# A change to a kernel

A Trainium2 kernel in raw Bass. Each change is traced through the code before it is run; then its result is given, and at the end why.

## The inputs

From the reference program:

~~~python
D_MODEL = 1024
BATCH = 1
SEQ = 512
DEPTH = 2
CHUNK = 64
N_META = 16
EPS = 1e-6
NEG = -1e30
D_FF = 2816
MIX_A = D_MODEL // 2
CONV_W = 3
B_HEADS = 8
B_KV_HEADS = 2
B_GROUP = B_HEADS // B_KV_HEADS
B_HEAD_DIM = 64
WINDOW = 128
WINDOW_CHUNKS = WINDOW // CHUNK
N_BUCKETS = 32
MAX_DIST = 128
POOL_WIDTH = D_MODEL // 2
POOL_GROUPS = 4
POOL_GROUP_DIM = POOL_WIDTH // POOL_GROUPS
POOL_WINDOWS = (2, 4, 8, 16)
M_HEADS = 4
M_HEAD_DIM = 128
M_WIDTH = M_HEADS * M_HEAD_DIM
N_EVEN = (DEPTH + 1) // 2
N_ODD = DEPTH // 2
EV_IN = 3 * MIX_A + B_HEADS * B_HEAD_DIM + 2 * B_KV_HEADS * B_HEAD_DIM
EV_CAT = MIX_A + B_HEADS * B_HEAD_DIM
OD_IN = POOL_WIDTH + 4 * M_WIDTH + 2 * M_HEADS
OD_CAT = POOL_WIDTH + M_WIDTH
kernel_name = 'hybrid_conv_swa_pool_mlstm_macaron'
_drawn_inputs = setup_inputs
def setup_inputs(seed: int = 0) -> dict:
    key = jax.random.key(seed)
    ks = jax.random.split(key, 17)
    f32 = jnp.float32
    def nrm(k, shape, s):
        return jax.random.normal(k, shape, f32) * s
    x = nrm(ks[0], (BATCH, SEQ, D_MODEL), 1.0)
    meta_tokens = nrm(ks[1], (N_META, D_MODEL), 1.0)
    rel_bias = nrm(ks[2], (N_BUCKETS, B_HEADS), 0.3)
    norm_gains = 1.0 + nrm(ks[3], (DEPTH, 3, D_MODEL), 0.02)
    final_norm = 1.0 + nrm(ks[4], (D_MODEL,), 0.02)
    ffn_w_gate = nrm(ks[5], (DEPTH, 2, D_MODEL, D_FF), D_MODEL ** -0.5)
    ffn_w_up = nrm(ks[6], (DEPTH, 2, D_MODEL, D_FF), D_MODEL ** -0.5)
    ffn_w_down = nrm(ks[7], (DEPTH, 2, D_FF, D_MODEL), D_FF ** -0.5)
    ev_w_in = nrm(ks[8], (N_EVEN, D_MODEL, EV_IN), D_MODEL ** -0.5)
    ev_conv_w = nrm(ks[9], (N_EVEN, CONV_W, MIX_A), CONV_W ** -0.5)
    ev_sinks = nrm(ks[10], (N_EVEN, B_HEADS), 0.5)
    ev_w_out = nrm(ks[11], (N_EVEN, EV_CAT, D_MODEL), EV_CAT ** -0.5)
    od_w_in = nrm(ks[12], (N_ODD, D_MODEL, OD_IN), D_MODEL ** -0.5)
    f_bias = jnp.broadcast_to(jnp.linspace(3.0, 6.0, M_HEADS, dtype=f32), (N_ODD, M_HEADS))
    od_b_gates = jnp.concatenate([jnp.zeros((N_ODD, M_HEADS), f32), f_bias], axis=-1) \
        + nrm(ks[13], (N_ODD, 2 * M_HEADS), 0.1)
    od_pool_w = nrm(ks[14], (N_ODD, POOL_GROUPS, POOL_GROUP_DIM, POOL_GROUP_DIM), POOL_GROUP_DIM ** -0.5)
    od_pool_scale = 0.5 + nrm(ks[15], (N_ODD, POOL_WIDTH), 0.05)
    od_w_out = nrm(ks[16], (N_ODD, OD_CAT, D_MODEL), OD_CAT ** -0.5)
    return {'x': x, 'meta_tokens': meta_tokens, 'rel_bias': rel_bias, 'norm_gains': norm_gains,
            'final_norm': final_norm, 'ffn_w_gate': ffn_w_gate, 'ffn_w_up': ffn_w_up, 'ffn_w_down': ffn_w_down,
            'ev_w_in': ev_w_in, 'ev_conv_w': ev_conv_w, 'ev_sinks': ev_sinks, 'ev_w_out': ev_w_out,
            'od_w_in': od_w_in, 'od_b_gates': od_b_gates, 'od_pool_w': od_pool_w,
            'od_pool_scale': od_pool_scale, 'od_w_out': od_w_out}
def setup_inputs(seed=0):
    import zlib
    import numpy as np
    out = dict(_drawn_inputs(seed))
    spreads = {}
    factors = {'final_norm': 2.871, 'ev_sinks': 8.0, 'od_pool_scale': 3.196}
    for name, (base, spread) in spreads.items():
        noise = np.random.default_rng([zlib.crc32(name.encode()), seed]).standard_normal(out[name].shape)
        drawn = base * np.exp(spread * noise) if base else spread * noise
        out[name] = __import__('jax').numpy.asarray(drawn.astype(out[name].dtype))
    for name, factor in factors.items():
        out[name] = (out[name] * factor).astype(out[name].dtype)
    return out
~~~

## The kernel

This version passes the check below. Parts that the changes do not touch are left out, as marked.

~~~python
import concourse.bass as bass
from concourse import mybir
from contextlib import ExitStack
F32 = mybir.dt.float32
F32R = mybir.dt.float32r
ALU = mybir.AluOpType
ACT = mybir.ActivationFunctionType
AX = mybir.AxisListType
P = 128
D_MODEL = 1024
D_FF = 2816
N_META = 16
SEQ = 512
L = N_META + SEQ
# ... lines 15 to 17 left out
FT = D_FF // P
HALF = L // 2
BACK = 256
FRONT = L - BACK
RING = 4
CW = 8 * P
# ... lines 24 to 26 left out
PASS_F0 = (0, 10)
PASS_F = (10, 12)
# ... lines 29 to 33 left out
B11, B12, T1, B21, B22, T3, T2, T4 = range(8)
HIGH_AT = {B11: 0, T1: 1, B22: 2, T3: 3, T2: 4, T4: 5}
# ... lines 36 to 41 left out
CHUNK, TILE, COUNT = {}, {}, {}
_n = _t = 0
for _name, _chunks, _tiles in RING_STAGES:
    CHUNK[_name], TILE[_name], COUNT[_name] = _n, _t, _chunks
    _n, _t = _n + _chunks, _t + _tiles
CHUNKS, TILES = _n, _t
GROUP, PASS_OF = {}, {}
_n = 0
for _q in range(4):
    for _p in range(2):
        _count = (PASS_F[_p] - (STD_F if (_q, _p) == (0, 0) else 0)) // 2
        GROUP[_q, _p] = (_n, _count)
        for _g in range(_n, _n + _count):
            PASS_OF[_g] = (_q, _p)
        _n += _count
def down_name(q, p):
    return f"ffn{q}" + "ab"[p]
def group_f(g):
    q, p = PASS_OF[g]
    return PASS_F0[p] + (STD_F if (q, p) == (0, 0) else 0) + 2 * (g - GROUP[q, p][0])
def raw_slot(kind, g):
# ... lines 63 to 68 stand in the diff
    return RING_FORMS.index("s1" if leads(g) and kind == "s3" else kind)
def form_slot(kind, g):
    if kind == "a11":
        return 4
    if kind == ("s1" if leads(g) else "s3"):
        return 5
    return (CHUNK[down_name(*PASS_OF[g])] + ring_place(kind, g)) % RING
RAW_COUNT, RAW_BEFORE = {}, {}
_held, _loads = {}, [0] * RING
def _placed(key, slot):
    RAW_BEFORE[key] = _held.get(slot)
    _loads[slot] += 1
    RAW_COUNT[key] = 16 * _loads[slot]
    _held[slot] = key
for _name, _chunks, _tiles in RING_STAGES:
    if _name[:3] == "ffn" and _name[4] in "ab":
        _first, _count = GROUP[int(_name[3]), "ab".index(_name[4])]
# ... lines 86 to 97 left out
def tiles_before(tile, slot=None):
    slot = acc_slot(tile) if slot is None else slot
# ... lines 100 to 105 left out
MH = 4
# ... lines 107 to 124 left out
def trunk(nc, x_dram, gains, w_gu, w_dn, ev_in, ev_out, od_in, od_out, conv_w, sinks, rel_bias, gate_b, pool_w,
          pool_scale, ident_in, onehot_in, causal_in, sel_in, out):
    table_dram = nc.dram_tensor("bias_table", [P, 8, TABLE], F32, kind="Internal").ap()
    with ExitStack() as ctx:
        def sb(name, shape, dt=F32):
            return ctx.enter_context(nc.sbuf_tensor(name, shape, dt))
# ... lines 131 to 137 stand in the diff
        wl = sb("wl", [P, 6, CW], F32R)
# ... lines 139 to 150 stand in the diff
        causal = sb("causal", [P, P])
        g_sb = sb("g_sb", [P, 7 * KT])
        ones = sb("ones", [P, P])
        ident = sb("ident", [P, P])
        rb_far = sb("rb_far", [P, 8])
        sink_sb = sb("sink_sb", [P, 8])
        conv_sb = sb("conv_sb", [P, 12])
        pools_sb = sb("pools_sb", [P, 4])
        gateb_sb = sb("gateb_sb", [P, 1])
        root_warm = sb("root_warm", [P, 16])
        eps_sb = sb("eps_sb", [P, 1])
        row = L * 4
        ff_at = (nc.sbuf_base + 31) // 32 * 32
        ff = sb("ff", [P, 8, 4, HALF])
        hs_at = (nc.sbuf_base + 31) // 32 * 32
        hs = sb("hs", [P, PASS_F[1], 2, L], F32R)
        fh_at = (nc.sbuf_base + 31) // 32 * 32
        fh = sb("fh", [P, 6, 4, HALF], F32R)
        fh_end = fh_at + 6 * 4 * HALF * 4
        fl = nc.alloc_sbuf_tensor_at("fl", [P, 8, 4, HALF], F32R, offset=ff_at)
# ... lines 171 to 233 left out
        cols = od0("cols", [P, 8, MH])
# ... lines 235 to 242 left out
        psum = ctx.enter_context(nc.psum_tensor("psum", [P, 8, 512], F32))
# ... lines 244 to 246 left out
        raw_in = [sem(f"raw_in{j}") for j in range(RING)]
        table_out, bias_in, odd_in, stored = sem("table_out"), sem("bias_in"), sem("odd_in"), sem("stored")
        ones_set = sem("ones_set")
        table_done, table_ready = sem("table_done"), sem("table_ready")
        wh_ready, wl_ready, chunk_done = sem("wh_ready"), sem("wl_ready"), sem("chunk_done")
        acc_free = sem("acc_free")
# ... lines 253 to 256 left out
        silu_ready, hh_ready, hl_ready = sem("silu_ready"), sem("hh_ready"), sem("hl_ready")
# ... lines 258 to 280 left out
        p1_done, p2_done, p3_done, p4_done = sem("p1_done"), sem("p2_done"), sem("p3_done"), sem("p4_done")
        p5_done, p6_done, p7_done = sem("p5_done"), sem("p6_done"), sem("p7_done")
        p1_copied, u_copied, p7_out, u_out = sem("p1_copied"), sem("u_copied"), sem("p7_out"), sem("u_out")
        c22_out, a_out, c21_out, b_scaled, b_up = sem("c22_out"), sem("a_out"), sem("c21_out"), sem("b_scaled"), sem("b_up")
        silu_a, silu_b, high_a, high_b = sem("silu_a"), sem("silu_b"), sem("high_a"), sem("high_b")
        xg_ready, t1_ready, t2_ready, t_ready = sem("xg_ready"), sem("t1_ready"), sem("t2_ready"), sem("t_ready")
        first_high, others_high, t1_negative = sem("first_high"), sem("others_high"), sem("t1_negative")
# ... lines 288 to 293 stand in the diff
        def halves(ap2d, real):
            return (ap2d[:, N_META:L] if real else ap2d[:, 0:L]).rearrange("p (h t) -> p h t", h=2)
        def width(real):
            return BACK if real else HALF
        def std_product(f):
            return up2 if f == STD_F - 1 else up[:, :]
        def acc(slot, real=False):
            return psum[:, 2 * slot, 0:SEQ] if real else psum[:, 2 * slot:2 * slot + 2, 0:HALF]
        def parts(slot, real=False):
            if real:
                return [(psum[:, 2 * slot, 0:SEQ], slice(N_META, L))]
            return [(psum[:, 2 * slot + j, 0:HALF], slice(HALF * j, HALF * (j + 1))) for j in range(2)]
# ... lines 306 to 308 left out
            return psum[:, 2 * slot + 1, BACK * part:BACK * (part + 1)]
        def f32(ap):
            return ap.bitcast(F32)
        def ss_part(part):
# ... lines 313 to 318 stand in the diff
            return name == "od_out" or name[:4] == "ffn3"
        def store(queue, first, count, a, b):
            dst = out[first:first + count, :, a - N_META:b - N_META].rearrange("m p t -> p m t")
            queue.dma_start(dst, x[:, first:first + count, a:b]).then_inc(stored, 16)
        @block.sync
        def _(sp):
            def freed(key):
# ... lines 326 to 328 left out
                if before in RAW_COUNT and not isinstance(before, tuple):
                    sp.wait_ge(wl_ready, before + 1)
# ... lines 331 to 334 left out
                elif kind == "a21":
                    sp.wait_ge(s3_low if leads(g) else s1_low, g + 1)
                elif kind == "a22":
                    sp.wait_ge(a22_low, g + 1)
                else:
                    sp.wait_ge(s4_sum, g + 1)
                    sp.wait_ge(p2_done, 2 * g + 2)
            def load(n, src, cols=CW):
                slot = n % RING
                freed(n)
                sp.dma_start(raw[:, slot, 0:cols], src).then_inc(raw_in[slot], 16)
            def group_loads(q, p):
                first, count = GROUP[q, p]
                for g in range(first, first + count):
                    for kind in QUARTERS:
# ... lines 350 to 353 left out
                        sp.dma_start(raw[:, slot, :].rearrange("p (s c) -> p s c", s=2),
                                     w_gu[at:at + 2, :, half:half + 512].rearrange("s p c -> p s c")).then_inc(raw_in[slot], 16)
            def down_loads(q, p, order):
                base, wide = CHUNK[down_name(q, p)], PASS_F[p] // 2
                for i, m in enumerate(order):
                    if (q, p) == (0, 0):
                        sp.wait_ge(table_kept, 1)
                        sp.dma_start(bass.AP(tensor=table_dram.tensor, offset=TABLE * i, ap=[[TABLE, 1], [8 * TABLE, P], [1, TABLE]]),
                                     sq[i:i + 1, 0:TABLE].unsqueeze(1).to_broadcast([1, P, TABLE])).then_inc(table_out, 16)
# ... lines 363 to 365 left out
            sp.dma_start(raw[:, 0, 0:CW // 2], w_gu[0, :, 0:CW // 2]).then_inc(half_in, 16)
            for m in range(KT):
                if m == 2:
                    sp.dma_start(raw[:, 0, CW // 2:CW], w_gu[0, :, CW // 2:CW]).then_inc(raw_in[0], 16)
# ... lines 370 to 388 left out
            sp.wait_ge(table_out, 16 * 8)
            sp.wait_ge(chunk_done, CHUNK["ev_in"])
# ... lines 391 to 410 left out
            sp.wait_ge(chunk_done, CHUNK["od_in"])
# ... lines 412 to 435 left out
        def _(act):
            def high(n):
                slot = n % RING
                act.wait_ge(raw_in[slot], RAW_COUNT[n])
                for (q, p), (first, count) in GROUP.items():
                    at = n - CHUNK[down_name(q, p)]
                    if 0 <= at < RING:
                        form = (p6_done, p5_done, p3_done, p4_done)[at]
                        act.wait_ge(form, 2 * (first + count))
                if n >= RING:
                    act.wait_ge(chunk_done, n - RING + 1)
                act.activation(wh[:, slot, :], raw[:, slot, :], ACT.Copy).then_inc(wh_ready, 1)
            def next_high(n):
                if n + RING < CHUNKS:
                    high(n + RING)
            warmed = [0]
            def warm(function):
                at = warmed[0]
# ... lines 454 to 456 left out
            def ring_done(kind, g):
                q, p = PASS_OF[g]
                if leads(g):
                    act.wait_ge(chunk_done, CHUNK[down_name(q, p)] - RING + ring_place(kind, g) + 1)
            def high_a11(g):
                act.wait_ge(raw_in[raw_slot("a11", g)], RAW_COUNT["a11", g])
                if g:
                    act.wait_ge(p1_done, 2 * g)
                act.activation(wh[:, 4, :], raw_quarter("a11", g), ACT.Copy).then_inc(a11_high, 1)
            def high_s3(g):
                act.wait_ge(s3_sum, g + 1)
                if leads(g):
# ... lines 469 to 471 left out
                    act.activation(wh[:, form_slot("s3", g), :], raw_quarter("a21", g), ACT.Copy).then_inc(s3_high, 1)
                else:
                    act.activation(wh[:, 5, :], ws[:, 5, :], ACT.Copy).then_inc(s3_high, 1)
            def high_s2(g):
# ... lines 476 to 479 left out
                act.activation(wh[:, form_slot("s2", g), :], raw_quarter("a11", g), ACT.Copy).then_inc(s2_high, 1)
            def high_s1(g):
                act.wait_ge(s1_sum, g + 1)
                if leads(g):
                    act.activation(wh[:, 5, :], ws[:, 5, :], ACT.Copy).then_inc(s1_high, 1)
                else:
                    act.wait_ge(p7_done if leads(g - 1) else p5_done, 2 * g)
                    act.activation(wh[:, form_slot("s1", g), :], raw_quarter("a21", g), ACT.Copy).then_inc(s1_high, 1)
            def high_s4(g):
                act.wait_ge(s4_sum, g + 1)
                act.activation(wh[:, form_slot("s4", g), :], ws[:, form_slot("s4", g), :], ACT.Copy).then_inc(s4_high, 1)
            def high_a22(g):
                ring_done("a22", g)
                act.wait_ge(raw_in[raw_slot("a22", g)], RAW_COUNT["a22", g])
# ... lines 494 to 499 stand in the diff
                at = B11 if m < 4 else B21
                act.activation(ff[:, at:at + 2, m % 4, 0:width(real)], halves(x[:, m, :], real), ACT.Copy,
                               scale=gain(v, m)).then_inc(xg_ready, 1)
            def first_forms(q, j, real):
                w = width(real)
                act.wait_ge(t1_ready, 4 * q + j + 1)
                act.activation(fh[:, 0:2, j, 0:w], ff[:, B11:T1 + 1:2, j, 0:w], ACT.Copy).then_inc(first_high, 1)
                act.activation(ff[:, T2, j, 0:w], ff[:, T1, j, 0:w], ACT.Copy, scale=-1.0).then_inc(t1_negative, 1)
            def other_forms(q, j, real):
                w = width(real)
                act.wait_ge(t_ready, 4 * q + j + 1)
                act.activation(fh[:, 2:6, j, 0:w], ff[:, B22:T4 + 1, j, 0:w], ACT.Copy).then_inc(others_high, 1)
            def square(v, i, m, real=False):
                lo = N_META if real else 0
                if v == 1 and i == 0:
                    act.wait_ge(table_out, 16 * 8)
                act.wait_ge(ss_zero, v + 1)
                act.wait_ge(ss_ready, i + KT * v)
                act.activation(sq[:, lo:L], x[:, m, lo:L], ACT.Square).then_inc(sq_ready, 1)
# ... lines 519 to 531 left out
            def p1_copy(n, real):
                g, base = n // 2, 4 * (n % 2)
                act.wait_ge(p1_done, n + 1)
                if g == GROUP[PASS_OF[g]][0]:
                    act.wait_ge(acc_free, tiles_before(TILE[down_name(*PASS_OF[g])], 2 * (n % 2) + 1))
                act.activation(psum[:, base + 2, 0:width(real)], psum[:, base, 0:width(real)], ACT.Copy).then_inc(p1_copied, 1)
            def u_copy(n, real):
# ... lines 539 to 541 left out
                act.activation(psum[:, base + 1, 0:width(real)], psum[:, base + 2, 0:width(real)], ACT.Copy).then_inc(u_copied, 1)
            def p7_copy(n, real):
                to = halves((up2 if n % 2 else gate2), real)[:, 1, :]
                act.wait_ge(p7_done, n + 1)
                act.activation(to, psum[:, 4 * (n % 2) + 3, 0:width(real)], ACT.Copy, scale=-1.0).then_inc(p7_out, 1)
            def u_negative(n, real):
                to = halves((up2 if n % 2 else gate2), real)[:, 0, :]
                act.wait_ge(p6_done, n + 1)
                act.activation(to, psum[:, 4 * (n % 2) + 2, 0:width(real)], ACT.Copy, scale=-1.0).then_inc(u_out, 1)
            def hidden_high(g, real, b):
# ... lines 552 to 556 left out
                else:
                    act.wait_ge(a_out, 2 * g + 2)
                    act.activation(hs[:, k, 0, lo:L], up[:, lo:L], ACT.Copy).then_inc(high_a, 1)
            def groups(q, p):
                real = q == 3
                lo = N_META if real else 0
                first, count = GROUP[q, p]
                end = first + count
                for g in range(first, end):
# ... lines 566 to 568 left out
                    if g == first:
                        p1_copy(2 * g + 1, real)
                        high_a22(g)
                        high_a11(g + 1)
                        if q and not p:
# ... lines 574 to 579 stand in the diff
                        high_a22(g)
                        hidden_high(g - 1, real, 1)
                    if g == first:
                        u_negative(2 * g, real)
                        if (q, p) == (0, 0):
                            act.wait_ge(hl_ready, STD_F)
# ... lines 586 to 593 left out
                        high_s3(g + 1)
                    if g > first:
                        u_copy(2 * g + 1, real)
                        act.wait_ge(hl_ready, FT * q + group_f(g))
# ... lines 598 to 603 stand in the diff
                        high_s2(g + 1)
                    act.wait_ge(a_out, 2 * g + 1)
                    act.activation(gate[:, lo:L], gate[:, lo:L], ACT.Silu).then_inc(silu_a, 1)
# ... lines 607 to 610 left out
                n = CHUNK[down_name(q, p)]
# ... lines 612 to 625 left out
            def down(q, p):
# ... lines 627 to 634 left out
                for i in range(KT):
# ... lines 636 to 641 left out
                    if not real:
                        act.wait_ge(chunk_done, n + 2 * i + 2)
                        act.wait_ge(acc_free, t + i)
# ... lines 645 to 647 left out
                    if p and (i < KT - 1 or not last):
                        act.wait_ge(acc_free, t + i + 1)
# ... lines 650 to 659 left out
                        x_gain(q + 1, i, False)
                    if g is not None and i == 4:
                        high_a11(g)
# ... lines 663 to 668 stand in the diff
                        high_s1(g)
                    if g is not None and i == 6:
                        high_s2(g)
# ... lines 672 to 674 left out
            def out_tiles(name, q):
                n, t, g, real = CHUNK[name], TILE[name], GROUP[q, 0][0], real_from(name)
                for i in range(KT):
# ... lines 678 to 681 left out
                    act.wait_ge(acc_free, t + i + 1)
# ... lines 683 to 698 left out
            act.activation(wh[:, 0, 0:CW // 2], raw[:, 0, 0:CW // 2], ACT.Copy).then_inc(half_high, 1)
            act.wait_ge(gains_in, 16)
            for m in range(KT):
                if m == 2:
                    act.wait_ge(raw_in[0], 16)
                    act.activation(wh[:, 0, CW // 2:CW], raw[:, 0, CW // 2:CW], ACT.Copy).then_inc(wh_ready, 1)
# ... lines 705 to 714 left out
            for m in range(KT):
                if m >= 2:
                    act.wait_ge(ss_ready, m - 1)
                act.activation((sq, up)[m % 2][:, :], x[:, m, :], ACT.Square).then_inc(sq_ready, 1)
            high_sum(0)
            act.activation(sq[0:8, 0:TABLE], table[:, :], ACT.Copy).then_inc(table_kept, 1)
            def std_silu(f):
                act.wait_ge(acc_free, 2 * f + 1)
                act.activation(gate[:, :], gate[:, :], ACT.Silu).then_inc(silu_ready, 1)
            def std_hidden(f):
                act.wait_ge(acc_free, 2 * f + 2)
# ... lines 726 to 903 left out
        def _(pool):
# ... lines 905 to 919 left out
            for s in range(EV_TILES):
                if s == 4:
                    pool.wait_ge(acc_free, TILE["ev_in"] + 5)
# ... lines 923 to 927 left out
                if s == 5:
                    pool.wait_ge(acc_free, TILE["ev_in"] + 6)
# ... lines 930 to 934 left out
                if s >= 7 and (s - 7) % 3 == 0:
                    j = (s - 7) // 3
                    pool.wait_ge(acc_free, TILE["ev_in"] + s + 1)
# ... lines 938 to 941 left out
            for s in range(OD_TILES):
                if s == 0:
                    pool.wait_ge(chunk_done, CHUNK["od_in"])
# ... lines 945 to 954 left out
                if OD_ORDER[s][0] == "p":
                    g = OD_ORDER[s][1]
                    w = POOL_WINDOWS[g]
                    pool.wait_ge(acc_free, TILE["od_in"] + s + 1)
# ... lines 959 to 967 left out
                    pool.tensor_tensor(d[:, N_META:L], d[:, N_META:L], pool_u[:, N_META:L],
                                       ALU.subtract).then_inc(pool_ready, 1)
# ... lines 970 to 978 left out
        def _(dve):
            steps = [0]
            def link(ins):
                steps[0] += 1
                ins.then_inc(dve_step, 1)
                dve.wait_ge(dve_step, steps[0])
            def low(n):
                slot = n % RING
                dve.wait_ge(wh_ready, n + 1)
                dve.tensor_tensor(wl[:, slot, :], raw[:, slot, :], f32(wh[:, slot, :]), ALU.subtract).then_inc(wl_ready, 1)
            def low_gates(n):
                slot = n % RING
                dve.wait_ge(wh_ready, n + 1)
                beside = wh[:, slot, :].rearrange("p (k c) -> p k c", k=KT)
                source = raw[:, slot, :].rearrange("p (k c) -> p k c", k=KT)
                dve.tensor_tensor(beside[:, :, 64:100], source[:, :, 0:36], f32(beside[:, :, 0:36]),
                                  ALU.subtract).then_inc(wl_ready, 1)
            def next_low(n):
                if n + RING == CHUNK["od_in"]:
                    low_gates(n + RING)
                elif n + RING < CHUNKS:
                    low(n + RING)
            def low_a11(g):
                dve.wait_ge(a11_high, g + 1)
                dve.tensor_tensor(wl[:, 4, :], raw_quarter("a11", g), f32(wh[:, 4, :]), ALU.subtract).then_inc(a11_low, 1)
            def sum_s3(g):
                dve.wait_ge(raw_in[raw_slot("a11", g)], RAW_COUNT["a11", g])
                dve.wait_ge(raw_in[raw_slot("a21", g)], RAW_COUNT["a21", g])
                if leads(g):
                    dve.wait_ge(s1_sum, g + 1)
                    dve.tensor_tensor(raw_quarter("a21", g), raw_quarter("a11", g), raw_quarter("a21", g), ALU.add).then_inc(s3_sum, 1)
                else:
                    dve.wait_ge(p5_done if leads(g - 1) else p7_done, 2 * g)
                    dve.tensor_tensor(ws[:, 5, :], raw_quarter("a11", g), raw_quarter("a21", g), ALU.add).then_inc(s3_sum, 1)
# ... lines 1013 to 1016 left out
            def sum_s1(g):
                dve.wait_ge(raw_in[raw_slot("a21", g)], RAW_COUNT["a21", g])
                dve.wait_ge(raw_in[raw_slot("a22", g)], RAW_COUNT["a22", g])
# ... lines 1020 to 1023 left out
                dve.tensor_tensor(s1_full(g), raw_quarter("a21", g), raw_quarter("a22", g), ALU.add).then_inc(s1_sum, 1)
            def sum_s2(g):
# ... lines 1026 to 1028 left out
                dve.tensor_tensor(raw_quarter("a11", g), raw_quarter("a11", g), s1_full(g), ALU.add).then_inc(s2_sum, 1)
            def low_s3(g):
                slot = form_slot("s3", g)
                dve.wait_ge(s3_high, g + 1)
                dve.tensor_tensor(wl[:, slot, :], s3_full(g), f32(wh[:, slot, :]), ALU.subtract).then_inc(s3_low, 1)
            def low_s2(g):
                slot = form_slot("s2", g)
                dve.wait_ge(s2_high, g + 1)
                dve.tensor_tensor(wl[:, slot, :], raw_quarter("a11", g), f32(wh[:, slot, :]), ALU.subtract).then_inc(s2_low, 1)
            def low_s1(g):
# ... lines 1039 to 1041 left out
                dve.tensor_tensor(wl[:, slot, :], s1_full(g), f32(wh[:, slot, :]), ALU.subtract).then_inc(s1_low, 1)
            def sum_s4(g):
                q, p = PASS_OF[g]
                slot = form_slot("s4", g)
                if g == GROUP[q, p][0]:
                    dve.wait_ge(chunk_done, CHUNK[down_name(q, p)] - RING + 3)
                if g:
                    dve.wait_ge(p3_done, 2 * g)
                dve.wait_ge(raw_in[raw_slot("a12", g)], RAW_COUNT["a12", g])
                dve.wait_ge(s2_sum, g + 1)
                dve.tensor_tensor(ws[:, slot, :], raw_quarter("a12", g), raw_quarter("a11", g), ALU.add).then_inc(s4_sum, 1)
            def low_s4(g):
                slot = form_slot("s4", g)
                dve.wait_ge(s4_high, g + 1)
                dve.tensor_tensor(wl[:, slot, :], ws[:, slot, :], f32(wh[:, slot, :]), ALU.subtract).then_inc(s4_low, 1)
            def low_a22(g):
# ... lines 1058 to 1063 stand in the diff
                dve.tensor_tensor(ss[:, lo:L], ss[:, lo:L], sq[:, lo:L], ALU.add).then_inc(ss_ready, 1)
                dve.wait_ge(ss_ready, i + (KT * v + 1))
            def low_sum(v):
                dve.wait_ge(ss_high, SPLIT[v] + 1)
                dve.tensor_tensor(ss_part(1), ss[:, :], f32(ss_part(0)), ALU.subtract).then_inc(ss_low, 1)
            def low_x(v, m, to):
                dve.wait_ge(xh_ready, m + (KT * SPLIT[v] + 1))
                dve.scalar_tensor_tensor(out=to[:, m, 1, :], in0=x[:, m, :], scalar=gain(v, m),
                                         in1=f32(to[:, m, 0, :]), op0=ALU.mult, op1=ALU.subtract).then_inc(xl_ready, 1)
            def first_sums(q, j, real):
                w = width(real)
                dve.wait_ge(xg_ready, KT * q + ORDER.index(j) + 1)
                dve.tensor_tensor(ff[:, T1, j, 0:w], ff[:, B11, j, 0:w], ff[:, B12, j, 0:w], ALU.subtract).then_inc(t1_ready, 1)
            def first_low(q, j, real):
                w = width(real)
                dve.wait_ge(first_high, 4 * q + j + 1)
                dve.wait_ge(t1_negative, 4 * q + j + 1)
                dve.tensor_tensor(fl[:, B11:T1 + 1:2, j, 0:w], ff[:, B11:T1 + 1:2, j, 0:w], f32(fh[:, 0:2, j, 0:w]),
                                  ALU.subtract).then_inc(first_ready, 1)
            def other_sums(q, j, real):
# ... lines 1084 to 1086 left out
                dve.tensor_tensor(ff[:, T2, j, 0:w], ff[:, T2, j, 0:w], ff[:, B22, j, 0:w], ALU.subtract).then_inc(t2_ready, 1)
                dve.tensor_tensor(ff[:, T3, j, 0:w], ff[:, B22, j, 0:w], ff[:, B12, j, 0:w], ALU.subtract)
                dve.wait_ge(t2_ready, 4 * q + j + 1)
                dve.scalar_tensor_tensor(out=ff[:, T4, j, 0:w], in0=ff[:, T2, j, 0:w], scalar=-1.0, in1=ff[:, B21, j, 0:w],
                                         op0=ALU.mult, op1=ALU.subtract).then_inc(t_ready, 1)
            def other_low(q, j, real):
                w = width(real)
                dve.wait_ge(others_high, 4 * q + j + 1)
                dve.tensor_tensor(fl[:, B22:T4 + 1, j, 0:w], ff[:, B22:T4 + 1, j, 0:w], f32(fh[:, 2:6, j, 0:w]),
                                  ALU.subtract).then_inc(form_ready, 1)
# ... lines 1097 to 1138 left out
            def c22(n, real):
# ... lines 1140 to 1142 left out
                if leads(g):
# ... lines 1144 to 1148 left out
                    dve.tensor_tensor(bank, bank, u, ALU.subtract).then_inc(u_added, 1)
# ... lines 1150 to 1152 left out
                dve.tensor_tensor(to, to, psum[:, 4 * (n % 2) + 1, 0:width(real)], ALU.subtract).then_inc(c22_out, 1)
            def c21(n, real):
# ... lines 1155 to 1157 left out
                dve.tensor_tensor(to, to, psum[:, 4 * (n % 2) + 3, 0:width(real)], ALU.subtract).then_inc(c21_out, 1)
# ... lines 1159 to 1161 left out
            def up_a_out(g, real):
                dve.wait_ge(p3_done, 2 * g + 2)
                dve.wait_ge(silu_a, g + 1)
                dve.tensor_tensor(halves(up, real), rows_a(4, real), halves(gate, real), ALU.mult).then_inc(a_out, 1)
# ... lines 1166 to 1174 left out
            def hidden_low(g, real, b):
# ... lines 1176 to 1183 left out
                dve.tensor_tensor(hs[:, k, 1, lo:L], source[:, lo:L], f32(hs[:, k, 0, lo:L]), ALU.subtract).then_inc(hl_ready, 1)
            def groups(q, p):
# ... lines 1186 to 1189 left out
                for g in range(first, end):
                    if g == first:
# ... lines 1192 to 1207 left out
                        gate_b_scale(g, real)
                        continue
                    if g > first + 1:
# ... lines 1211 to 1218 stand in the diff
                    up_b_gate(g - 1, real)
                    low_s4(g)
                    hidden_low(g - 1, real, 1)
# ... lines 1222 to 1229 left out
                        sum_s2(g + 1)
                        low_s3(g + 1)
                    else:
# ... lines 1233 to 1238 stand in the diff
                hidden_low(end - 1, real, 0)
                c21(2 * end - 1, real)
                up_b_gate(end - 1, real)
# ... lines 1242 to 1244 left out
            def down(q, p):
                name = down_name(q, p)
                n = CHUNK[name]
                ring_next = (q, p) in ((0, 1), (2, 1))
                last = (q, p) == (3, 1)
                g = None if ring_next or last else GROUP[(q, 1) if p == 0 else (q + 1, 0)][0]
                order = ORDER if (q, p) == (1, 1) else range(KT)
                for i, m in enumerate(order):
# ... lines 1253 to 1258 left out
                    dve.wait_ge(acc_free, TILE[name] + i)
                    if q == 3:
                        real_residual(m, i % 4).then_inc(acc_free, 1)
                    else:
                        down_residual(m, i % 4).then_inc(acc_free, 1)
                    if ring_next or i < 6:
                        next_low(n + 2 * i + 1)
                    if ring_next:
                        v = V_FFN[q] + 1
                        low_x(v, m, xs)
# ... lines 1269 to 1278 left out
                        low_a11(g)
                    if g is not None and i == 5:
                        sum_s1(g)
                    if g is not None and i == 6:
# ... lines 1283 to 1288 stand in the diff
                        sum_s3(g)
                    if g is not None and i == 6:
                        low_s2(g)
                        low_s3(g)
                if ring_next:
                    low_sum(V_FFN[q] + 1)
            def out_tiles(name, q):
                n, t, g, v, real = CHUNK[name], TILE[name], GROUP[q, 0][0], V_FFN[q], real_from(name)
                for i, m in enumerate(ORDER):
                    dve.wait_ge(chunk_done, n + i + 1)
                    residual(m, acc_slot(t + i), real).then_inc(acc_free, 1)
# ... lines 1300 to 1320 left out
            def std_gate(f):
                dve.wait_ge(chunk_done, 2 * f + 1)
                scaled(two(gate[:, :]), 2 * f % 4).then_inc(acc_free, 1)
            def std_up(f):
                dve.wait_ge(chunk_done, 2 * f + 2)
                dve.wait_ge(silu_ready, f + 1)
                dve.tensor_tensor(two(std_product(f)), acc((2 * f + 1) % 4), two(gate[:, :]), ALU.mult).then_inc(acc_free, 1)
            def std_low(f):
                dve.wait_ge(hh_ready, f + 1)
                dve.tensor_tensor(hs[:, f, 1, :], std_product(f), f32(hs[:, f, 0, :]), ALU.subtract).then_inc(hl_ready, 1)
# ... lines 1331 to 1335 left out
            dve.tensor_tensor(wl[:, 0, 0:CW // 2], raw[:, 0, 0:CW // 2], f32(wh[:, 0, 0:CW // 2]),
                              ALU.subtract).then_inc(half_low, 1)
            dve.wait_ge(gains_in, 16)
            for m in range(KT):
                if m == 2:
                    dve.wait_ge(wh_ready, 1)
                    dve.tensor_tensor(wl[:, 0, CW // 2:CW], raw[:, 0, CW // 2:CW], f32(wh[:, 0, CW // 2:CW]),
                                      ALU.subtract).then_inc(wl_ready, 1)
# ... lines 1344 to 1346 left out
            for m in range(KT):
                dve.wait_ge(sq_ready, m + 1)
                dve.tensor_tensor(ss[:, :], ss[:, :], (sq, up)[m % 2][:, :], ALU.add).then_inc(ss_ready, 1)
# ... lines 1350 to 1672 left out
        def _(pe):
# ... lines 1674 to 1691 left out
            def from_x(n, tile, v=None, real=False, first=False, between=None, wide=False, beside=False, both=xs):
# ... lines 1693 to 1698 left out
                for k in range(KT):
                    if halved and k == KT // 2:
                        pe.wait_ge(wl_ready, 1)
# ... lines 1702 to 1717 left out
            def free(tile):
                if tiles_before(tile):
                    pe.wait_ge(acc_free, tiles_before(tile))
            def pair_sums(v, real):
                t = TILE[down_name(PASS_OF_V[v], 0)]
                pe.wait_ge(acc_free, tiles_before(t, 1))
                pe.wait_ge(acc_free, tiles_before(t, 3))
# ... lines 1725 to 1729 left out
            def product(weights, slot, s, x_form, bank, start, real, q=None):
                w = width(real)
                for j in range(4):
                    if q is not None:
                        pe.wait_ge(first_ready if x_form in (B11, T1) else form_ready, 4 * q + j + 1)
                    cols = slice(512 * s + P * j, 512 * s + P * (j + 1))
                    high_x, low_x = fh[:, HIGH_AT[x_form], j, 0:w], fl[:, x_form, j, 0:w]
                    pe.matmul(psum[:, bank, 0:w], wh[:, slot, cols], high_x, start=start and j == 0, stop=False,
                              skip_group_check=True)
                    pe.matmul(psum[:, bank, 0:w], wh[:, slot, cols], low_x, start=False, stop=False, skip_group_check=True)
                    last = pe.matmul(psum[:, bank, 0:w], wl[:, slot, cols], high_x, start=False, stop=j == 3,
                                     skip_group_check=True)
                return last
            def fresh(n, slot):
                g = n // 2
                q, p = PASS_OF[g]
                if g == GROUP[q, p][0]:
                    pe.wait_ge(acc_free, tiles_before(TILE[down_name(q, p)], slot))
# ... lines 1748 to 1751 left out
            def p1(n, real, q=None):
                s = n % 2
                pe.wait_ge(a11_low, n // 2 + 1)
                fresh(n, 2 * s)
                product(wh, 4, s, B11, 4 * s, True, real, q).then_inc(p1_done, 1)
            def p7(n, real, q=None):
                s = n % 2
                g = n // 2
                pe.wait_ge(s3_low, g + 1)
                fresh(n, 2 * s + 1)
                if leads(g) and PASS_OF[g][1] == 0 and PASS_OF[g][0]:
                    pe.wait_ge(root_ready, V_FFN[PASS_OF[g][0]] + 1)
                product(wh, form_slot("s3", n // 2), s, T3, 4 * s + 3, True, real, q).then_inc(p7_done, 1)
            def p6(n, real, q=None):
                s, g = n % 2, n // 2
                pe.wait_ge(s2_low, g + 1)
                pe.wait_ge(p1_copied, n + 1)
                product(wh, form_slot("s2", g), s, T2, 4 * s + 2, False, real, q).then_inc(p6_done, 1)
# ... lines 1770 to 1777 stand in the diff
                    last = pe.matmul(psum[:, 4 * s, 0:w], raw[:, slot, 512 * s + P * j:512 * s + P * (j + 1)],
                                     ff[:, B21, j, 0:w], start=False, stop=j == 3, skip_group_check=True)
                last.then_inc(p2_done, 1)
            def p5(n, real, q=None):
                s, g = n % 2, n // 2
                pe.wait_ge(s1_low, g + 1)
                if leads(g):
                    fresh(n, 2 * s)
                else:
                    pe.wait_ge(u_copied, n + 1 - 2 * leading(g))
                product(wh, form_slot("s1", g), s, T1, 4 * s + 1, leads(g), real, q).then_inc(p5_done, 1)
            def p3(n, real, q=None):
                s, g = n % 2, n // 2
                pe.wait_ge(s4_low, g + 1)
                pe.wait_ge(c22_out, n + 1)
                product(wh, form_slot("s4", g), s, B22, 4 * s + 1, False, real, q).then_inc(p3_done, 1)
            def p4(n, real, q=None):
                s, g = n % 2, n // 2
                pe.wait_ge(a22_low, g + 1)
                pe.wait_ge(p7_out, n + 1)
                product(wh, form_slot("a22", g), s, T4, 4 * s + 3, False, real, q).then_inc(p4_done, 1)
            def ffn(q, p):
# ... lines 1800 to 1803 left out
                for g in range(first, end):
                    n = 2 * g
                    if g == first:
                        p1(n, real, new)
                        p5(n, real, new)
                        p1(n + 1, real, new)
                        p5(n + 1, real, new)
                        p2(n, real, new)
                        p2(n + 1, real, new)
                        if q and not p:
                            pair_sums(V_FFN[q], real)
                        p6(n, real, new)
                        p6(n + 1, real, new)
                        p7(n, real, new)
                        p7(n + 1, real, new)
                        p4(n, real, new)
                        p3(n, real, new)
                        p3(n + 1, real, new)
                        p4(n + 1, real, new)
# ... lines 1823 to 1828 stand in the diff
                    if g > first + 1:
                        p4(n - 1, real)
                    p2(n, real)
                    p5(n, real)
                    p1(n + 1, real)
                    p7(n + 1, real)
                    p3(n, real)
                    p6(n + 1, real)
                    p4(n, real)
                    p2(n + 1, real)
                    p5(n + 1, real)
                base, t = CHUNK[down_name(q, p)], TILE[down_name(q, p)]
                wide = PASS_F[p] // 2
                hidden = FT * q + PASS_F0[p]
                for i in range(KT):
# ... lines 1844 to 1855 left out
                    for part in range(2):
                        n = base + 2 * i + part
                        pe.wait_ge(wl_ready, n + 1)
                        if i == 0 and part == 0:
                            pe.wait_ge(hl_ready, hidden + wide)
                        for k in range(wide * part, wide * (part + 1)):
# ... lines 1862 to 1864 left out
                            if i == 0 and part == 1 and k >= 2 * wide - 2:
                                pe.wait_ge(hl_ready, hidden + k + 1)
# ... lines 1867 to 1871 left out
                        if i == 0 and part == 0:
                            pe.wait_ge(hl_ready, hidden + 2 * wide - 2)
            def mixed(name, m, ready, real=False):
                n, t = CHUNK[name] + m, TILE[name] + m
                free(t)
                pe.wait_ge(wl_ready, n + 1)
# ... lines 1878 to 2167 left out
    data = {
        "x_t": x_t, "gains": gains, "w_gate_up": gate_up, "w_down": down, "ev_in": ev_i, "ev_out": ev_o,
        "od_in": od_i, "od_out": tiles(np.asarray(od_w_out)[0]),
        "conv_w": np.asarray(ev_conv_w)[0].reshape(3, 4, P).transpose(2, 1, 0).reshape(P, 12),
        "sinks": np.repeat(np.asarray(ev_sinks)[:, order], P, axis=0),
        "rel_bias": np.asarray(rel_bias)[:, order], "gate_b": gate_b,
# ... lines 2174 to 2187 left out
~~~

## The check

Each version is built for the chip and then run in the instruction-level simulator with its race detector on. The run must end, and the outputs must be finite and agree with the reference within bounds. A version can fail by a data race, a semaphore race, a deadlock, NaN or inf, wrong values, a read of memory that it has not written, or a refusal by the build. The simulator fills memory that was never written with NaN and refuses most reads of bytes that still belong to an earlier tile.

## Change 1, to the kernel above

~~~diff
--- before.py
+++ after.py
@@ -63,6 +63,11 @@
     return (CHUNK[down_name(*PASS_OF[g])] + QUARTERS.index(kind)) % RING
 def leads(g):
     return g == GROUP[PASS_OF[g]][0]
+def plain(g):
+    q, p = PASS_OF[g]
+    return p == 0 and g < GROUP[q, p][0] + 2
+def parted(g):
+    return sum(not plain(h) for h in range(g + 1))
 def leading(g):
     return sum(leads(h) for h in range(g + 1))
 def ring_place(kind, g):
@@ -131,7 +136,9 @@
         def sem(name):
             return ctx.enter_context(nc.semaphore(name))
         x = sb("x", [P, KT, L])
+        raw_at = (nc.sbuf_base + 31) // 32 * 32
         raw = sb("raw", [P, RING, CW])
+        raw_low = nc.alloc_sbuf_tensor_at("raw_low", [P, RING, CW], F32R, offset=raw_at)
         wh_at = (nc.sbuf_base + 31) // 32 * 32
         wh = sb("wh", [P, 6, CW], F32R)
         wl_at = (nc.sbuf_base + 31) // 32 * 32
@@ -139,12 +146,15 @@
         ws = nc.alloc_sbuf_tensor_at("ws", [P, 6, CW], F32, offset=wl_at)
         rms = sb("rms", [P, L])
         gate = sb("gate", [P, L])
-        up = sb("up", [P, L])
         ss = sb("ss", [P, L])
-        sq = sb("sq", [P, L])
         spare_at = (nc.sbuf_base + 31) // 32 * 32
         spare = sb("spare", [P, 3, L + 2])
         sb("spare_end", [P, 8])
+        sq_at = (nc.sbuf_base + 31) // 32 * 32
+        sq = sb("sq", [P, L])
+        up = sb("up", [P, L])
+        high_12 = nc.alloc_sbuf_tensor_at("high_12", [P, CW], F32R, offset=spare_at + (8 * (L + 2) + 31) // 32 * 32)
+        first_12 = nc.alloc_sbuf_tensor_at("first_12", [P, CW], F32R, offset=sq_at)
         ss_parts = nc.alloc_sbuf_tensor_at("ss_parts", [P, 2, L], F32R, offset=spare_at + (4 * (L + 2) + 31) // 32 * 32)
         gate2, up2 = spare[:, 0, 2:2 + L], spare[:, 1, 0:L]
         ones_r = sb("ones_r", [P, P], F32R)
@@ -288,6 +298,7 @@
         form_ready, first_ready, u_added = sem("form_ready"), sem("first_ready"), sem("u_added")
         down_front, down_back, down_scaled = sem("down_front"), sem("down_back"), sem("down_scaled")
         table_kept = sem("table_kept")
+        a12_split, b21_split = sem("a12_split"), sem("b21_split")
         block = ctx.enter_context(nc.Block())
         def two(ap2d, real=False):
             return ap2d[:, N_META:L] if real else ap2d.rearrange("p (a b) -> p a b", a=2)
@@ -313,6 +324,8 @@
             return ss_parts[:, part, :]
         def gain(v, m):
             return g_sb[:, bass.ds(KT * v + m, 1)]
+        def a12_in(g):
+            return first_12 if leads(g) else high_12
         def raw_quarter(kind, g):
             return raw[:, raw_slot(kind, g), :]
         def real_from(name):
@@ -494,6 +507,21 @@
                 if g:
                     act.wait_ge(p4_done, 2 * g)
                 act.activation(wh[:, form_slot("a22", g), :], raw_quarter("a22", g), ACT.Copy).then_inc(a22_high, 1)
+            def high_a12(g):
+                q, p = PASS_OF[g]
+                act.wait_ge(raw_in[raw_slot("a12", g)], RAW_COUNT["a12", g])
+                act.wait_ge(p2_done, 2 * g)
+                if leads(g):
+                    act.wait_ge(hl_ready, FT * q + PASS_F0[p])
+                    if q == 0:
+                        act.wait_ge(table_out, 16 * 8)
+                else:
+                    act.wait_ge(acc_free, TILE[down_name(q, p)])
+                act.activation(a12_in(g)[:, :], raw_quarter("a12", g), ACT.Copy).then_inc(a12_split, 1)
+            def high_b21(q, real):
+                w = width(real)
+                act.wait_ge(t_ready, 4 * q + 4)
+                act.activation(fl[:, B12, :, 0:w], ff[:, B21, :, 0:w], ACT.Copy).then_inc(b21_split, 1)
             def split_x(v, m, to):
                 act.activation(to[:, m, 0, :], x[:, m, :], ACT.Copy, scale=gain(v, m)).then_inc(xh_ready, 1)
             def gained(v, m, real):
@@ -574,6 +602,8 @@
                             pair_root(V_FFN[q], real)
                             warm(ACT.Silu)
                     if g > first:
+                        if not plain(g):
+                            high_a12(g)
                         hidden_high(g - 1, real, 0)
                         u_copy(2 * g, real)
                         high_s4(g)
@@ -598,6 +628,8 @@
                     p7_copy(2 * g + 1, real)
                     if g > first:
                         u_negative(2 * g + 1, real)
+                    if q and not p and g == first + 1:
+                        high_b21(q, real)
                     if g + 1 == end:
                         high(CHUNK[down_name(q, p)])
                     if g == first:
@@ -663,6 +695,10 @@
                     if g is not None and i == 7:
                         p1_copy(2 * g, real)
                         high_s4(g)
+                        if not p:
+                            high_a12(g)
+                    if (q, p) == (0, 0) and i == 1:
+                        high_b21(0, False)
                     if x_next:
                         x_high(q + 1, i, False)
                     if g is not None and i == 5:
@@ -1058,6 +1094,15 @@
                 slot = form_slot("a22", g)
                 dve.wait_ge(a22_high, g + 1)
                 dve.tensor_tensor(wl[:, slot, :], raw_quarter("a22", g), f32(wh[:, slot, :]), ALU.subtract).then_inc(a22_low, 1)
+            def low_a12(g):
+                dve.wait_ge(a12_split, 2 * parted(g) - 1)
+                dve.tensor_tensor(raw_low[:, raw_slot("a12", g), :], raw_quarter("a12", g), f32(a12_in(g)[:, :]),
+                                  ALU.subtract).then_inc(a12_split, 1)
+            def low_b21(q, real):
+                w = width(real)
+                dve.wait_ge(b21_split, 2 * q + 1)
+                dve.wait_ge(p2_done, 2 * GROUP[q, 0][0] + 4)
+                dve.tensor_tensor(fl[:, B21, :, 0:w], ff[:, B21, :, 0:w], f32(fl[:, B12, :, 0:w]), ALU.subtract).then_inc(b21_split, 1)
             def add_square(v, i, real=False):
                 lo = N_META if real else 0
                 dve.wait_ge(sq_ready, i + (KT * v + 1))
@@ -1211,8 +1256,13 @@
                         c22(2 * g - 1, real)
                     low_s2(g)
                     low_s1(g)
-                    up_a_out(g - 1, real)
+                    if g == first + 1:
+                        up_a_out(g - 1, real)
                     sum_s4(g)
+                    if not plain(g):
+                        low_a12(g)
+                    if g > first + 1:
+                        up_a_out(g - 1, real)
                     hidden_low(g - 1, real, 0)
                     if g > first + 1:
                         c21(2 * g - 1, real)
@@ -1233,6 +1283,8 @@
                         low(n)
                     c21(2 * g, real)
                     gate_b_scale(g, real)
+                    if q and not p and g == first + 1:
+                        low_b21(q, real)
                 c22(2 * end - 1, real)
                 low(n + 1)
                 up_a_out(end - 1, real)
@@ -1283,6 +1335,10 @@
                         low_s1(g)
                     if g is not None and i == 7:
                         low_s4(g)
+                        if not p:
+                            low_a12(g)
+                    if (q, p) == (0, 0) and i == 2:
+                        low_b21(0, False)
                     if x_next:
                         x_low(q + 1, i, False)
                     if g is not None and i == 5:
@@ -1770,8 +1826,20 @@
             def p2(n, real, q=None):
                 s, g = n % 2, n // 2
                 w, slot = width(real), raw_slot("a12", g)
+                pe.wait_ge(p1_copied, n + 1)
+                if not plain(g):
+                    pe.wait_ge(b21_split, 2 * PASS_OF[g][0] + 2)
+                    pe.wait_ge(a12_split, 2 * parted(g))
+                    for j in range(4):
+                        cols = slice(512 * s + P * j, 512 * s + P * (j + 1))
+                        high_x, low_x = fl[:, B12, j, 0:w], fl[:, B21, j, 0:w]
+                        pe.matmul(psum[:, 4 * s, 0:w], a12_in(g)[:, cols], high_x, start=False, stop=False, skip_group_check=True)
+                        pe.matmul(psum[:, 4 * s, 0:w], a12_in(g)[:, cols], low_x, start=False, stop=False, skip_group_check=True)
+                        last = pe.matmul(psum[:, 4 * s, 0:w], raw_low[:, slot, cols], high_x, start=False, stop=j == 3,
+                                         skip_group_check=True)
+                    last.then_inc(p2_done, 1)
+                    return
                 pe.wait_ge(raw_in[slot], RAW_COUNT["a12", g])
-                pe.wait_ge(p1_copied, n + 1)
                 for j in range(4):
                     if q is not None:
                         pe.wait_ge(xg_ready, KT * q + ORDER.index(4 + j) + 1)
@@ -1823,6 +1891,18 @@
                         continue
                     p1(n, real)
                     p7(n, real)
+                    if p and g == first + 1:
+                        p6(n, real)
+                        p5(n, real)
+                        p1(n + 1, real)
+                        p7(n + 1, real)
+                        p2(n, real)
+                        p3(n, real)
+                        p6(n + 1, real)
+                        p4(n, real)
+                        p2(n + 1, real)
+                        p5(n + 1, real)
+                        continue
                     if g > first + 1:
                         p3(n - 1, real)
                     p6(n, real)
~~~

### Trace

1. The diff in order.
- `plain`, `parted`: index helpers over groups.
- `raw_low`: F32R alias of `raw`. `up` and `sq` move behind `spare_end`. `high_12` and `first_12` are 4096-byte aliases.
- Two semaphores, `a12_split` and `b21_split`, and the selector `a12_in`.
- ScalarE: `high_a12` writes a 12-alias; `high_b21` writes `fl[:, B12]`. Calls are added in `groups` and `down`.
- VectorE: `low_a12` writes `raw_low` in place; `low_b21` writes `fl[:, B21]` in place. `up_a_out` moves behind `sum_s4` for g > first+1.
- TensorE: `p2` takes three F32R matmuls per j when not plain; group first+1 of p=1 gets a new order.

2. Layout, with L = 528. `spare` takes 3·530·4 = 6360 bytes, and `spare_end` 32 more after rounding, so `sq` starts at relative 6400 and `up` at 8512. `high_12` starts at 4240 rounded up, 4256, and ends at 8352: it covers the tail of `spare`, `spare_end` and most of `sq`, but not `up`. `up2` spans 2120 to 4232, so it is clear of it, and `gate2` lies lower. `first_12` spans 6400 to 10496, over `sq` and most of `up`, which ends at 10624. `ss_parts` part 1 spans 4256 to 6368 and shares bytes with `high_12`. Nothing is added to the allocation.

3. Which groups are not plain? All of p=1, and p=0 from first+2. `STD_F` stands in left-out lines. The call `high_b21(0, False)` is in `down(0, 0)`, and `low_b21` waits there for `p2_done` 4. This suits a pass (0,0) of exactly two groups, so STD_F = 6. Three groups would wait for `b21_split` 2 before `down`, and one group could not give `p2_done` 4. The printed lines do not settle the constant; the placement is consistent with two.

4. Is `a12_split` exact? The scalar and vector increments alternate. `high_a12(g)` waits for `p2_done` 2g, and the previous non-plain `p2` waited for `2 * parted(g-1)`, so both earlier increments are in. For parted = 1 the values go 1, 2; for parted = 2, 3, 4. Waits at 2k-1 and 2k have one meaning each. `b21_split` reaches 2q+1 by ScalarE and 2q+2 by VectorE; the next q's first increment comes long after PE work that needed 2q+2. Neither is ambiguous.

5. Does every non-plain group get its high and low? Leads of p=1 get both at i = 7 of `down(q, 0)`, where g is set for every q, since `ring_next` and `last` are only true with p=1. The others get both inside `groups`. The lead of p=0 is plain and `if not p` skips it. Every count is supplied.

6. `raw_low` overwrites the a12 quarter. `sum_s4(g)` needs the full value: in `groups` it stands before `low_a12(g)` on the same vector queue. In `down`, `low_s4` stands before it and itself requires `s4_sum`. ScalarE's read is finished by `a12_split`. The next load of the slot waits for `s4_sum` and `p2_done` 2g+2, and `p2` waits for the low half. The removed `raw_in` wait on PE is carried by `high_a12`'s wait. No stale or overwritten quarter remains.

7. Can `first_12` hit live `up` or `sq`? `hl_ready` at FT·q+10 says all ten hidden tiles of pass 0 were split, so VectorE's reads of `up` are over; ScalarE's own reads precede. For q=0 the `table_out` wait of 128 protects the bias table in `sq`. Does that wait cycle? `high_s4(g)` stands just before and needs a12, whose load appears to be issued after `down_loads`, so the table DMAs are already issued. Next, `up_a_out(first)` rewrites `up` after `p3_done` 2·first+2; both lead `p2` calls precede `p3` on PE, and the Trainium skill's tensor page states that MATMULs start and complete in program order. Closed.

8. `high_12` for other groups waits for `p2_done` 2g and `acc_free` of the pass's tile base. In (0,1), first+1 follows the table stores through the lead's wait. For p=0, q≥1, first+2 follows `pair_sums`, the read of `ss`, into which the squares in `sq` were added, because PE ran it before `p6(first)`. The next squares come in `down` or later, behind `p2`. Scratch use of `sq` in left-out residual helpers cannot be checked.

9. `fl[:, B12]` replaces `ff[:, B12]`. Readers of B12 are T1 and T3. The wait `t_ready` 4q+4 follows T4 of the last j, issued after T3 on the same FIFO. No `product` uses B12. `low_b21` overwrites B21 after `p2_done` 2·first+4, that is after four plain halves, and after ScalarE's read. T4, the other reader, is earlier on VectorE. The next q rewrites both only after this q's PE work. Widths are 264, or 256 for q=3, on both sides.

10. Can `low_b21` stall for ever at first+1, q≥1? It needs `p2(2g+1)`. PE reaches this after `p4(2g)`, which `c21(2g)` in front already needs. The `p1_copied` needed is the one `p6(n+1)` waited for. Nothing later on VectorE is required.

11. Does `high_a12(g)` at the top of ScalarE's iteration block PE? It needs `p2(2g-1)`, whose inputs are p1 copies, `u_negative(2g-2)`, `p7_copy` and s4 from iteration g-1. For g > first+1, `low_a12(g)` on VectorE sits before `up_a_out(g-1)`, but `high_a12` does not need that `a_out`. ScalarE then waits for it in `hidden_high`, which VectorE supplies. No cycle.

12. New PE order at p=1, g = first+1: `p5(n)` needs `s1_low`, which VectorE gives before `low_a12`, and `u_copied`. `u_copy(2g)` needs `p6(n)`, and `hidden_high(g-1)` before it needs `a_out` 2g. `up_a_out(g-1)` needs `p3_done` 2g and `silu_a` g, both from the lead group. `p2(n)` accumulates in bank 4s while `p5` uses bank 4s+1, so no bits are cleared between. `p1(n+1)` and `p7(n+1)` have waits in left-out lines that should concern earlier groups. The order runs by hand.

13. Operands: both sides of each new matmul are F32R, written as such by ScalarE or VectorE into SBUF. The start flag is false after `p1`'s start, so p1's sum is kept. High·high, high·low and low·high match `product`'s arithmetic.

14. No fault is found. The riskiest access is `first_12` over `up` and `sq`; the `hl_ready` and `table_out` waits before it and `p3_done` after it close it. What remains open is the unseen `STD_F` and the left-out scratch users. The forecast is a pass.

Verdict before the run: it passes the check (chance of passing: 80 in 100).

### Result

The version read memory that it had not written, or went out of bounds.

~~~text
RuntimeError: Attempt to read data for sbuf tensor raw (id: 7) accessed memory that's potentially conflicting with
  - raw_low_49 (line 141, 
~~~

## Trying a fix

The message: a read through `raw` (id 7) met bytes last written through `raw_low`, declared at line 141; the text is cut there, so the reader is unnamed. `low_a12` writes all 1024 columns of the a12 slot. The next chunks in that slot belong to `down`; `down_loads` takes `wide = PASS_F[p] // 2`, so its left-out load likely brings 640 columns for p=0 and 768 for p=1. But `high(n)` and `low(n)` read `raw[:, slot, :]`, 1024 columns. The unloaded tail used to be an old quarter written through `raw`; the new in-place write made it foreign. Step 6 covered the quarter's use and reload, not the reload's width. Both readers must stop at the loaded columns. That keeps the in-place low half, and `product`'s whole-slot forms are unaffected.

~~~diff
--- before.py
+++ after.py
@@ -57,4 +57,10 @@
 def down_name(q, p):
     return f"ffn{q}" + "ab"[p]
+def chunk_cols(n):
+    for q, p in GROUP:
+        name = down_name(q, p)
+        if CHUNK[name] <= n < CHUNK[name] + COUNT[name]:
+            return PASS_F[p] // 2 * P
+    return CW
 def group_f(g):
     q, p = PASS_OF[g]
@@ -458,5 +464,6 @@
                 if n >= RING:
                     act.wait_ge(chunk_done, n - RING + 1)
-                act.activation(wh[:, slot, :], raw[:, slot, :], ACT.Copy).then_inc(wh_ready, 1)
+                cols = chunk_cols(n)
+                act.activation(wh[:, slot, 0:cols], raw[:, slot, 0:cols], ACT.Copy).then_inc(wh_ready, 1)
             def next_high(n):
                 if n + RING < CHUNKS:
@@ -1022,5 +1029,6 @@
                 slot = n % RING
                 dve.wait_ge(wh_ready, n + 1)
-                dve.tensor_tensor(wl[:, slot, :], raw[:, slot, :], f32(wh[:, slot, :]), ALU.subtract).then_inc(wl_ready, 1)
+                cols = chunk_cols(n)
+                dve.tensor_tensor(wl[:, slot, 0:cols], raw[:, slot, 0:cols], f32(wh[:, slot, 0:cols]), ALU.subtract).then_inc(wl_ready, 1)
             def low_gates(n):
                 slot = n % RING
~~~

`high` and `low` no longer touch the `raw_low` tail, and TensorE's down loop takes `wide` tiles of 128 columns per chunk, which are all still split. No semaphore count or byte of space changes. The risk is a left-out reader of a whole slot, a load of another width, or a second alias conflict over `sq`, `up` or `spare` hidden so far. The printed widths agree, so a pass is likelier than not. Chance of passing: 77 in 100.

The patched version passed the check.

The pass confirms that bounding the two reads, and the forms they write, removes the refusal, and that nothing checked needs the omitted columns; the patched version was not run on a chip. It cures the foreign read, adds no wait and gives up no part of the change. The load width was a guess at left-out lines, which the pass supports. "The next chunks in that slot belong to `down`" is true only after a pass's last group; otherwise the next load there is another quarter. The printed lines show no other place to mend.

## Why change 1 failed

The deciding rule, refusal of bytes that another tensor owns, comes from the check's statement and the message. Before the change the full-width reads met older values written under `raw`, so they passed. A full quarter load gives the bytes back to `raw`. A down chunk that is loaded after the last group of a pass, where that group is not plain, leaves a tail; the line that sets its width is left out. On a chip (not run) that tail would be leftover residuals copied into form columns that the pass shows are not needed.

The trace in hindsight. Step 6 went wrong. It followed the a12 slot to the next load, which "waits for `s4_sum` and `p2_done` 2g+2", and concluded "No stale or overwritten quarter remains". It checked ordering only, not which tensor name owns each byte afterwards. The printed signature `load(n, src, cols=CW)` and the write `raw[:, slot, 0:cols]` showed that a load may be shorter than the slot. No step visited `high` or `low`, which the diff leaves alone.

The layout figures of step 2 recount correctly, and so do the semaphore values of step 4. Step 10 says that `c21(2g)` already needs `p4(2g)`; the wait inside `c21` is not printed, so that was an inference stated as fact.

To carry over. When a change writes a ring slot under a new alias, compare the width of each later load into that slot, up to the one that rewrites all the alias's bytes, with the width of the unchanged reads that follow it. A shorter load leaves a tail owned by the alias, and the simulator refuses most reads through the old name that run into that tail before it is rewritten through the old name.
